# A change to a kernel

A Trainium2 kernel in Tile for eight cores. Each change is traced through the code before it is run; then its result is given, and at the end why.

## The inputs

From the reference program:

~~~python
D_MODEL = 1024
BATCH = 1
SEQ = 512
DEPTH = 1
PLE_DIM = 256
D_FF = 4 * D_MODEL
EPS = 1e-6
RET_HEADS = 4
RET_DK = 128
RET_DV = 256
RET_CHUNK = 128
RET_QK = RET_HEADS * RET_DK
RET_V = RET_HEADS * RET_DV
ATT_PATTERNS = ((128, 1), (512, 4), (2048, 16))
N_GROUPS = len(ATT_PATTERNS)
ATT_HEADS = 4
ATT_HD = 128
ATT_W = ATT_HEADS * ATT_HD
ROPE_THETA = 10000.0
N_BRANCH = 2
IN_SIZES = (RET_QK, RET_QK, RET_V, RET_V,
            N_GROUPS * ATT_W, N_GROUPS * ATT_W, N_GROUPS * ATT_W,
            N_BRANCH * D_MODEL)
D_IN = int(sum(IN_SIZES))
IN_OFFSETS = tuple(int(o) for o in np.cumsum(IN_SIZES)[:-1])
kernel_name = "hybrid_gated_retention_dilated_attn_block"
_drawn_inputs = setup_float32
def setup_float32(seed: int = 0) -> dict:
    key = jax.random.key(0)
    ks = jax.random.split(key, 20)
    f32 = jnp.float32
    def nrm(k, shape, scale):
        return jax.random.normal(k, shape, f32) * scale
    def gain(k, shape):
        return 1.0 + 0.02 * jax.random.normal(k, shape, f32)
    return {
        "x": nrm(ks[0], (BATCH, SEQ, D_MODEL), 1.0),
        "p": nrm(ks[1], (DEPTH, BATCH, SEQ, PLE_DIM), 1.0),
        "w_in": nrm(ks[2], (DEPTH, D_MODEL, D_IN), D_MODEL ** -0.5),
        "b_gate": nrm(ks[3], (DEPTH, N_BRANCH * D_MODEL), 0.01),
        "g_mix": gain(ks[4], (DEPTH, D_MODEL)),
        "q_gain": gain(ks[5], (DEPTH, N_GROUPS, ATT_HD)),
        "k_gain": gain(ks[6], (DEPTH, N_GROUPS, ATT_HD)),
        "ret_gn": gain(ks[7], (DEPTH, RET_V)),
        "w_ret_out": nrm(ks[8], (DEPTH, RET_V, D_MODEL), RET_V ** -0.5),
        "w_att_out": nrm(ks[9], (DEPTH, ATT_W, D_MODEL), ATT_W ** -0.5),
        "w_o": nrm(ks[10], (DEPTH, D_MODEL, D_MODEL), D_MODEL ** -0.5),
        "g_mlp": gain(ks[11], (DEPTH, D_MODEL)),
        "w_up": nrm(ks[12], (DEPTH, D_MODEL, D_FF), D_MODEL ** -0.5),
        "w_down": nrm(ks[13], (DEPTH, D_FF, D_MODEL), D_FF ** -0.5),
        "g_ple": gain(ks[14], (DEPTH, D_MODEL)),
        "w_ple_proj": nrm(ks[15], (DEPTH, PLE_DIM, D_MODEL), PLE_DIM ** -0.5),
        "w_ple_gate": nrm(ks[16], (DEPTH, D_MODEL, D_MODEL), D_MODEL ** -0.5),
    }
def setup_float32(seed=0):
    import zlib
    import numpy as np
    out = dict(_drawn_inputs(seed))
    spreads = {}
    factors = {'b_gate': 28.29,
     'g_mix': 4.202,
     'q_gain': 39.781,
     'k_gain': 39.525,
     'ret_gn': 21.755,
     'g_mlp': 12.223,
     'g_ple': 200.0,
     'p': 8.0,
     'w_ple_proj': 8.0,
     'w_ple_gate': 8.0}
    for name, (base, spread) in spreads.items():
        noise = np.random.default_rng([zlib.crc32(name.encode()), seed]).standard_normal(out[name].shape)
        drawn = base * np.exp(spread * noise) if base else spread * noise
        out[name] = __import__('jax').numpy.asarray(drawn.astype(out[name].dtype))
    for name, factor in factors.items():
        out[name] = (out[name] * factor).astype(out[name].dtype)
    return out
def setup_inputs():
    return {k: jnp.asarray(v).astype(jnp.bfloat16) for k, v in setup_float32(0).items()}
~~~

## The kernel

This version passes the check below. Parts that the changes do not touch are left out, as marked.

~~~python
import numpy as np
import concourse.bass as bass
from concourse import mybir
import concourse.tile as tile
BF = mybir.dt.bfloat16
F32 = mybir.dt.float32
A = mybir.ActivationFunctionType
OP = mybir.AluOpType
G8 = [list(range(8))]
EPS = 1e-6
def input_shard_spec():
    eight = ("core_a", "core_b", "hbm")
    return {
        "w_up": (None, None, eight),
        "w_down": (None, eight, None),
    }
def _slots(par):
    return [par, par + 2, 1 - par, 3 - par]
def _tables():
    import ml_dtypes
    bf = ml_dtypes.bfloat16
    t = np.arange(128)
    att_f = 10000.0 ** (-np.arange(0, 128, 2, dtype=np.float32) / 128)
    ret_f = (1.0 / (10000.0 ** np.linspace(0.0, 1.0, 64, dtype=np.float32))).astype(np.float32)
    rope = np.zeros((2, 128, 2, 4, 128), np.float32)
    masks = np.zeros((2, 128, 6, 128), np.float32)
    rmask = np.zeros((2, 128, 4, 128), np.float32)
    gam = np.zeros((8, 128, 6), np.float32)
    x = t[:, None] - t[None, :]
    for par in range(2):
        sl = _slots(par)
        for s, r in enumerate(sl):
            pos = (4 * t + r).astype(np.float32)
            for i, f in enumerate((att_f, ret_f)):
                ang = (pos[:, None] * f[None, :].astype(np.float32)).astype(np.float64)
                c, sn = np.cos(ang), np.sin(ang)
                rope[par, :, i, s] = np.concatenate([c, sn], 1)
        for i, delta in enumerate((0, -1, 1, 2 * par - 1)):
            d = 4 * x + delta
            masks[par, :, i] = np.where((d >= 0) & (d <= 128), 0, -1e30)
        masks[par, :, 4] = np.where(x >= 0, 0, -1e30)
        masks[par, :, 5] = np.where((x >= 0) & (x % 4 == 0), 0, -1e30)
        for i, delta in enumerate((-1, 0, 2 * par - 1, 0)):
            rmask[par, :, i] = (4 * x + delta >= 0).T
        for h in range(4):
            lg = np.log1p(-np.exp2(-5.0 - h))
            for b in range(2):
                gam[2 * h + par, :, b] = np.exp(lg * (4 * t + sl[b]))
            for s in range(4):
                gam[2 * h + par, :, 2 + s] = np.exp(-lg * (4 * t + sl[s])) * 128 ** -0.5
    perm = np.zeros((64, 64), np.float32)
    for q in range(64):
        par, b, t16 = q // 32, (q // 16) % 2, q % 16
        perm[4 * t16 + 2 * b + par, q] = 1
    return (rope.reshape(2, 128, -1), masks.reshape(2, 128, -1).astype(bf),
            rmask.reshape(2, 128, -1).astype(bf), gam, perm.astype(bf))
def kernel(tc, ins, outs):
    nc = tc.nc
    out = outs[0]
    rope_np, mask_np, rmask_np, gam_np, perm_np = _tables()
    rope_d = nc.inline_tensor(rope_np, name="rope_tab")
    mask_d = nc.inline_tensor(mask_np, name="mask_tab")
    rmask_d = nc.inline_tensor(rmask_np, name="rmask_tab")
    gam_d = nc.inline_tensor(gam_np, name="gam_tab")
    import ml_dtypes
    ident_d = nc.inline_tensor(np.eye(128, dtype=np.float32).astype(ml_dtypes.bfloat16), name="ident_tab")
    perm_d = nc.inline_tensor(perm_np, name="perm_tab")
    pid = nc.sync.partition_id()
    par = nc.sync.snap(pid % 2)
    hd = nc.sync.snap(pid // 2)
    from contextlib import ExitStack
    with ExitStack() as ctx:
        pool = ctx.enter_context(tc.sbuf_pool(name="main", bufs=1))
        wk = ctx.enter_context(tc.sbuf_pool(name="wk", bufs=3))
        psp = ctx.enter_context(tc.psum_pool(name="ps", bufs=1))
        def T(shape, dt, name, tag=None):
            return pool.tile(shape, dt, name=name, tag=tag or name)
        def zps(name="z"):
            return psp.tile([128, 512], F32, name=name, tag="z", bufs=4)
        def tps(name="tp"):
            return psp.tile([128, 8, 128], BF, name=name, tag="t", bufs=2)
        def sps(name="s"):
            return psp.tile([128, 1024], F32, name=name, tag="s", bufs=1)
        ld = nc.sync.dma_start
        x = ins["x"][0]
# ... lines 86 to 100 stand in the diff
        resid = [par, par + 2, 1 - par, 3 - par]
        def ld_x(s):
            ld(out=xs[s], in_=xv[:, bass.ds(resid[s], 1), :].rearrange("t o d -> t (o d)"))
        wQ = T([128, 8, 1024], BF, "wQ", "R2")
        wV = T([128, 8, 384], BF, "wV")
        wRVG = T([128, 8, 512], BF, "wRVG", "R3")
        wG = T([128, 8, 256], BF, "wG")
        def ldw(tile_, j, base, width=128, reg=None):
            reg = hd if reg is None else reg
            ld(out=tile_[:, :, j:j + width], in_=w_in[:, :, bass.ds(reg * width + base, width)])
        AQ, AK, AV, GL = 3072, 4608, 6144, 7680
        rope = T([128, 2, 4, 128], F32, "rope", "R4")
# ... lines 113 to 139 stand in the diff
        ld(out=rm4[:].rearrange("p m c -> p (m c)"), in_=rmask_d[bass.ds(par, 1), :, :].rearrange("o p f -> p (o f)"))
        gnb = T([128, 256], BF, "gnb")
        ld(out=gnb[:], in_=ins["ret_gn"][0:1, bass.ds(hd * 256, 256)].broadcast_to([128, 256]))
# ... lines 143 to 148 stand in the diff
        po = T([64, 256], BF, "po")
        ld(out=xo[:], in_=x[bass.ds(pid * 64, 64), :])
        ld(out=po[:], in_=ins["p"][0, 0][bass.ds(pid * 64, 64), :])
        wro = T([128, 8, 1024], BF, "wro")
        wao = T([128, 4, 1024], BF, "wao")
        wo = T([128, 8, 1024], BF, "wo")
        wup = T([128, 8, 512], BF, "wup")
        wdn = T([128, 4, 1024], BF, "wdn")
        def ldbig(tile_, src, n):
            v = src.rearrange("(k p) n -> p k n", p=128)
            for k in range(0, n, 2):
                ld(out=tile_[:, k:k + 2, :], in_=v[:, k:k + 2, :])
        ldbig(wro, ins["w_ret_out"][0], 8)
        ldbig(wao, ins["w_att_out"][0], 4)
        ldbig(wo, ins["w_o"][0], 8)
        epst = T([128, 1], F32, "epst")
        nc.vector.memset(epst[:], EPS)
        mhalf = T([128, 2], F32, "mhalf")
        nc.vector.memset(mhalf[:], -0.5)
        ones = T([128, 128], BF, "ones")
        nc.vector.memset(ones[:], 1.0)
        onesf = T([128, 128], F32, "onesf")
        nc.vector.memset(onesf[:], 1.0)
        nl128 = T([128, 1], F32, "nl128")
        nc.vector.memset(nl128[:], -float(np.log(128.0)))
        st = T([128, 64], F32, "st")
# ... lines 175 to 181 stand in the diff
        nc.vector.tensor_copy(gm[:], vt[:, 0, 0:8])
        hT = T([128, 8, 512], BF, "hT", "R5")
        lnm = T([128, 4], F32, "lnm")
        lnr = T([128, 4], F32, "lnr")
        rho = T([128, 4], F32, "rho")
        rho2 = T([128, 4], F32, "rho2")
        rhoh = T([128, 4], F32, "rhoh")
        identf = T([128, 128], F32, "identf")
        nc.gpsimd.tensor_copy(identf[:], ident[:])
        def x_in(s):
            tp = tps()
            for k in range(8):
                nc.tensor.transpose(tp[:, k, :], xs[s][:, k * 128:(k + 1) * 128], ident[:])
            nc.vector.tensor_tensor(hT[:, :, s * 128:(s + 1) * 128], tp[:], gm[:].unsqueeze(2).broadcast_to([128, 8, 128]), op=OP.mult)
            junk = wk.tile([128, 1024], BF, name="junk", tag="junk", bufs=1)
            nc.scalar.activation(junk[:], xs[s], A.Square, accum_out=st[:, s:s + 1])
            c = slice(s, s + 1)
            nc.scalar.activation(lnm[:, c], st[:, c], A.Ln, scale=1.0 / 1024, bias=epst[:])
            nc.scalar.activation(rho[:, c], lnm[:, c], A.Exp, scale=-0.5)
            nc.scalar.activation(rho2[:, c], lnm[:, c], A.Exp, scale=-1.0, bias=nl128[:])
            nc.gpsimd.tensor_scalar_mul(lnr[:, c], lnm[:, c], -0.5)
        def mm(z, zc, s, w, c0, n):
            for k in range(8):
                nc.tensor.matmul(z[:, zc:zc + n], hT[:, k, s * 128:(s + 1) * 128], w[:, k, c0:c0 + n],
                                 start=(k == 0), stop=(k == 7))
        ss = T([128, 4, 8], F32, "ss")
        rr = T([128, 4, 8], F32, "rr")
        gain_of = [gains[:, 1, 0, :], gains[:, 0, 0, :], gains[:, 0, 1, :], gains[:, 1, 1, :], gains[:, 0, 2, :], gains[:, 1, 2, :]]
        last_norm = [None]
        u2 = lambda ap: ap.rearrange("p j (u c) -> p j u c", u=2)
        def norm_rope(z, parts, C, S):
            n = len(parts)
            for i, (s, j) in enumerate(parts):
                junk = wk.tile([128, 128], BF, name="junk2", tag="junk", bufs=1)
                nc.scalar.activation(junk[:], z[:, i * 128:(i + 1) * 128], A.Square, accum_out=ss[:, s, j:j + 1])
            i = 0
            while i < n:
                s, j = parts[i]
                e = i
                while e < n and parts[e][0] == s:
                    e += 1
                rc_ = rr[:, s, j:j + e - i]
                nc.scalar.activation(rc_, ss[:, s, j:j + e - i], A.Ln, scale=rho2[:, s:s + 1], bias=epst[:])
                last_norm[0] = nc.scalar.activation(rc_, rc_, A.Exp, scale=-0.5, bias=lnr[:, s:s + 1])
                i = e
            qn = wk.tile([128, 3, 128], F32, name="qn", bufs=2)
            for i, (s, j) in enumerate(parts):
                nc.vector.scalar_tensor_tensor(qn[:, i, :], z[:, i * 128:(i + 1) * 128], rr[:, s, j:j + 1], gain_of[j],
# ... lines 230 to 236 stand in the diff
            qk = wk.tile([128, 3, 128], BF, name="qk")
            nc.gpsimd.tensor_tensor(qk[:, 0:n, 0:64], t1[:, 0:n, 0:64], t2[:, 0:n, 64:128], op=OP.subtract)
            nc.gpsimd.tensor_tensor(qk[:, 0:n, 64:128], t1[:, 0:n, 64:128], t2[:, 0:n, 0:64], op=OP.add)
            return qk
        def tab(i, s, n):
            c = rope[:, i, s, 0:64].unsqueeze(1).unsqueeze(1).broadcast_to([128, n, 2, 64])
            d = rope[:, i, s, 64:128].unsqueeze(1).unsqueeze(1).broadcast_to([128, n, 2, 64])
            return c, d
        def tab23(i):
            c = rope[:, i, 2:4, 0:64].unsqueeze(2).broadcast_to([128, 2, 2, 64])
            d = rope[:, i, 2:4, 64:128].unsqueeze(2).broadcast_to([128, 2, 2, 64])
            return c, d
        def tr(qk, n, *dsts):
            tp = tps()
            for i in range(n):
                nc.tensor.transpose(tp[:, i, :], qk[:, i, :], ident[:])
            for (d, a, b) in dsts:
# ... lines 254 to 288 stand in the diff
        mm(z0, 256, 0, wQ, 640, 128)
        a2 = norm_rope(z0, [(0, 3), (0, 4), (0, 5)], *tab(0, 0, 3))
        mm(z1, 256, 1, wQ, 640, 128)
        a3 = norm_rope(z1, [(1, 3), (1, 4), (1, 5)], *tab(0, 1, 3))
# ... lines 293 to 300 stand in the diff
        z23 = zps()
        z0 = zps()
# ... lines 303 to 320 stand in the diff
        send = T([128, 8, 224], BF, "send")
        def att_scores(b):
            S = sps()
            blocks = [(qkT[:, 1, b, :], (qkT[:, 0, 0, :], qkT[:, 0, 1, :], k0T[:, 0, :], k0T[:, 1, :])[s]) for s in range(4)]
            blocks.append((qkT[:, 2, b, :], qkT[:, 3, b, :]))
            blocks.append((qkT[:, 4, b, :], qkT[:, 5, b, :]))
            for i, (q, k) in enumerate(blocks):
                nc.tensor.matmul(S[:, i * 128:(i + 1) * 128], q, k, start=True, stop=False)
                nc.tensor.matmul(S[:, i * 128:(i + 1) * 128], ident[:], mask[:, MI[b][i], :], start=False, stop=True)
            m = wk.tile([128, 4], F32, name="m")
            nc.vector.tensor_reduce(m[:, 0:1], S[:, 0:768], axis=mybir.AxisListType.X, op=OP.max)
            nc.vector.tensor_scalar_mul(m[:, 1:2], m[:, 0:1], -SC)
            P = wk.tile([128, 768], BF, name="P", bufs=2)
            nc.scalar.activation(P[:], S[:, 0:768], A.Exp, bias=m[:, 1:2], scale=SC, accum_out=m[:, 2:3])
            nc.vector.reciprocal(m[:, 3:4], m[:, 2:3])
            return P, m
        def att_pt(P):
            tp = tps()
            for i in range(6):
                nc.tensor.transpose(tp[:, i, :], P[:, i * 128:(i + 1) * 128], ident[:])
            PT = wk.tile([128, 6, 128], BF, name="PT", bufs=2)
            nc.vector.tensor_copy(PT[:], tp[:, 0:6, :])
            return PT
        def att_pv(b, PT, m):
            o = zps("o")
            vs = [v[:, s, 0, :] for s in range(4)] + [v[:, b, 1, :], v[:, b, 2, :]]
# ... lines 347 to 384 stand in the diff
            nc.scalar.activation(rv[:, s, :], z[:, c0:c0 + 256], A.Copy, scale=rho[:, s:s + 1])
        def silu(z, s):
            e = wk.tile([128, 256], F32, name="e", bufs=2)
            with tc.issue_after(pre1.ins):
# ... lines 389 to 420 stand in the diff
        vt = tps("vt")
        nc.tensor.transpose(vt[:, 0, 0:26], vecs[:], ident[0:26, 0:26])
        vec = T([128, 18], F32, "vec")
        nc.vector.tensor_copy(vec[:], vt[:, 0, 8:26])
        nb = T([128, 2], F32, "nb")
        nc.gpsimd.tensor_scalar_mul(nb[:], vec[:, 16:18], 0.5)
        def gate_mm(g):
            z = zps("zg")
            for k in range(8):
                nc.tensor.matmul(z[:], wG[:, k, g * 128:(g + 1) * 128], hT[:, k, :], start=(k == 0), stop=(k == 7))
            return z
        def gate_out(z, g):
            e = wk.tile([128, 512], F32, name="eg", tag="big", bufs=4)
            nc.vector.tensor_tensor(e[:], z[:], rhob[:], op=OP.mult)
            with tc.issue_after(pre1.ins):
                t = nc.scalar.activation(e[:], e[:], A.Tanh, scale=0.5, bias=nb[:, g:g + 1])
            nc.vector.tensor_scalar(
# ... lines 438 to 463 stand in the diff
        gate_out(zg, 0)
        zg = gate_mm(1)
        for b, y in ((0, y0), (1, y1)):
            nc.vector.scalar_tensor_tensor(yo[:, b, 1:3, :].rearrange("p f c -> p (f c)"), y[:, 0:256], my[:, 2 + b:3 + b],
                                           sg[:, b, :], op0=OP.mult, op1=OP.mult)
# ... lines 469 to 474 stand in the diff
            n = cc.remote_dma_broadcast_einops(rc[:], send[:], remote_sem=sem, rearrange="R p S f -> S p R f")
            cc.wait_inc(sem, n, acquire=[rc[:]])
        wpg = T([128, 8, 1024], BF, "wpg", "R2")
        wpp = T([128, 2, 1024], BF, "wpp")
        def hold(tile_, n, on):
            nc.gpsimd.tensor_copy(tile_[:, :, 0:1], on.unsqueeze(2).broadcast_to([128, n, 1]) if n else on)
        hold(wup, 8, rc[:, 0, 0:1])
        hold(wpp, 2, rc[:, 0, 0:1])
        hold(wdn, 4, rc[:, 0, 0:1])
        ldbig(wup, ins["w_up"][0], 8)
        ldbig(wpp, ins["w_ple_proj"][0], 2)
        ldbig(wdn, ins["w_down"][0], 4)
        xoT = T([128, 8, 64], BF, "xoT")
        tp = tps()
        for k in range(8):
            nc.tensor.transpose(tp[:, k, 0:64], xo[:, k * 128:(k + 1) * 128], perm[:])
        nc.vector.tensor_copy(xoT[:], tp[:, :, 0:64])
        poT = T([128, 2, 64], BF, "poT")
        tp = tps()
        for k in range(2):
            nc.tensor.transpose(tp[:, k, 0:64], po[:, k * 128:(k + 1) * 128], perm[:])
        nc.vector.tensor_copy(poT[:], tp[:, 0:2, 0:64])
        def rhs(h, f):
            return rc[:, 2 * h:2 * h + 2, f * 32:(f + 1) * 32]
        rb = zps("rb")
        ab = zps("ab")
        for ct in range(8):
            cs = slice(ct * 128, (ct + 1) * 128)
            for k in range(8):
                nc.tensor.matmul(rb[:, ct * 64:(ct + 1) * 64], wro[:, k, cs], rhs(k // 2, 1 + k % 2), start=(k == 0), stop=(k == 7))
        for ct in range(8):
            cs = slice(ct * 128, (ct + 1) * 128)
            for k in range(4):
                nc.tensor.matmul(ab[:, ct * 64:(ct + 1) * 64], wao[:, k, cs], rhs(k, 0), start=(k == 0), stop=(k == 3))
        mix = T([128, 8, 64], BF, "mix")
        ta = wk.tile([128, 8, 64], F32, name="ta", tag="big", bufs=4)
        tb = wk.tile([128, 8, 64], F32, name="tb", tag="big", bufs=4)
        def gated(dst, ps, g):
            gv = rc[:, 4 * g:4 * g + 4, 96:224].rearrange("p R (j q) -> p R j q", j=2)
            d4 = dst[:].rearrange("p (R j) q -> p R j q", j=2)
            p4 = ps[:].rearrange("p (R j q) -> p R j q", j=2, q=64)
            nc.vector.tensor_tensor(d4[:, 0::2], p4[:, 0::2], gv[:, 0::2], op=OP.mult)
            for hf in range(2):
                nc.vector.tensor_tensor(d4[:, 1::2, :, hf * 32:hf * 32 + 32], p4[:, 1::2, :, hf * 32:hf * 32 + 32],
                                        gv[:, 1::2, :, (1 - hf) * 32:(1 - hf) * 32 + 32], op=OP.mult)
        gated(ta, rb, 0)
        gated(tb, ab, 1)
        nc.vector.tensor_tensor(mix[:], ta[:], tb[:], op=OP.add)
        wop = zps("wop")
        for ct in range(8):
            for k in range(8):
                nc.tensor.matmul(wop[:, ct * 64:(ct + 1) * 64], wo[:, k, ct * 128:(ct + 1) * 128], mix[:, k, :],
                                 start=(k == 0), stop=(k == 7))
        x1 = T([128, 8, 64], F32, "x1")
        nc.vector.tensor_tensor(x1[:].rearrange("p c t -> p (c t)"), wop[:], xoT[:].rearrange("p c t -> p (c t)"), op=OP.add)
        with tc.issue_after(last_tanh.ins):
            pre2 = nc.scalar.preload_act_table_set("natural_log_exp_and_others")
        def col_norm(src, g0, dst):
            sq = wk.tile([128, 8, 64], BF, name="sq", bufs=1)
            nc.scalar.activation(sq[:], src[:], A.Square)
            sp = zps("ssp")
            for k in range(8):
                nc.tensor.matmul(sp[:, 0:64], ones[:], sq[:, k, :], start=(k == 0), stop=(k == 7))
            r = wk.tile([128, 64], F32, name="r")
            with tc.issue_after(pre2.ins):
                last_norm[0] = rsq(r[:], sp[:, 0:64], 1024)
            xg = wk.tile([128, 8, 64], F32, name="xg", tag="big", bufs=4)
            nc.vector.tensor_tensor(xg[:], src[:], vec[:, g0:g0 + 8].unsqueeze(2).broadcast_to([128, 8, 64]), op=OP.mult)
            nc.vector.tensor_tensor(dst[:], xg[:], r[:].unsqueeze(1).broadcast_to([128, 8, 64]), op=OP.mult)
        x1n = T([128, 8, 64], BF, "x1n")
        col_norm(x1, 0, x1n)
        xg_all = T([128, 8, 8, 64], BF, "xg_all", "R1")
        with tc.collective(replica_groups=G8, shared_outs=[xg_all[:]], sems=1) as cc:
            (sem,) = cc.sems
            n = cc.remote_dma_broadcast_einops(xg_all[:].rearrange("p r c t -> p r (c t)"),
                                               x1n[:].rearrange("p c t -> p (c t)"), remote_sem=sem, repeat="R p f -> S p R f")
            cc.wait_inc(sem, n, acquire=[xg_all[:]])
        hold(wpg, 8, xg_all[:, 0, 0, 0:1])
        ldbig(wpg, ins["w_ple_gate"][0], 8)
        u = T([128, 4, 512], BF, "u")
        for f in range(4):
            z = zps()
            for k in range(8):
                nc.tensor.matmul(z[:], wup[:, k, f * 128:(f + 1) * 128], xg_all[:, :, k, :], start=(k == 0), stop=(k == 7))
            rl = wk.tile([128, 512], F32, name="rl", tag="big", bufs=4)
            nc.scalar.activation(rl[:], z[:], A.Relu)
            nc.vector.tensor_tensor(u[:, f, :], rl[:], z[:], op=OP.mult)
# ... lines 562 to 567 left out
        with tc.collective(replica_groups=G8, shared_outs=[dra[:]], sems=NP) as cc:
            for i in range(NP):
                for c in range(CP):
                    ct = i * CP + c
                    z = zps()
                    for k in range(4):
                        nc.tensor.matmul(z[:], wdn[:, k, ct * 128:(ct + 1) * 128], u[:, k, :], start=(k == 0), stop=(k == 3))
                    (nc.vector.tensor_copy if c % 2 else nc.scalar.copy)(
# ... lines 576 to 580 left out
        pj = zps("pj")
# ... lines 582 to 588 left out
        for i in range(NP):
            z = zps("dsum")
            for r in range(8):
                nc.tensor.matmul(z[:, 0:CP * 64], ident[:], drecv[i][:, r].rearrange("p c t -> p (c t)"),
                                 start=(r == 0), stop=(r == 7))
            cs = slice(i * CP, (i + 1) * CP)
            nc.vector.tensor_tensor(x2[:, cs, :].rearrange("p c t -> p (c t)"), z[:, 0:CP * 64],
                                    x1[:, cs, :].rearrange("p c t -> p (c t)"), op=OP.add)
        x2n = T([128, 8, 64], BF, "x2n")
        col_norm(x2, 8, x2n)
        x2t = wk.tile([128, 512], F32, name="x2t", tag="big", bufs=4)
        for hf in range(2):
            tpf = zps("tpf")
            for c in range(4):
                nc.tensor.transpose(tpf[0:64, c * 128:(c + 1) * 128], x2[:, hf * 4 + c, :], identf[:])
            nc.scalar.copy(x2t[hf * 64:(hf + 1) * 64, :], tpf[0:64, :])
        gp = zps("gp")
# ... lines 606 to 609 left out
        eg = wk.tile([128, 512], F32, name="egp", tag="big", bufs=4)
        with tc.issue_after(last_norm[0].ins):
            nc.scalar.preload_act_table_set("exp_and_others")
            nc.scalar.activation(eg[:], gp[:], A.Tanh, scale=0.5)
        nc.vector.scalar_tensor_tensor(eg[:], eg[:], 1.0, pjs[:], op0=OP.add, op1=OP.mult)
        ob = T([128, 512], BF, "ob")
        nc.vector.tensor_tensor(ob[:], eg[:], x2t[:], op=OP.add)
# ... lines 617 to 630 left out
~~~

## The check

Each version is built for the chip and then run in the instruction-level simulator with its race detector on. The run must end, and the outputs must be finite and agree with the reference within bounds. A version can fail by a data race, a semaphore race, a deadlock, NaN or inf, wrong values, a read of memory that it has not written, or a refusal by the build. The simulator fills memory that was never written with NaN and refuses most reads of bytes that still belong to an earlier tile. Tile gives a tile its slot at its first write; tiles of one tag take their slots in the order in which the code first writes them, while other ready work may be reordered; a deadlock over slots is found when the kernel is built. The race detector takes semaphore waits and drains, with what follows from them, as order. Queue order serves between TensorE's matmuls and transposes, except in the row-tile case below; on another engine it does not order a compute instruction's write after an earlier compute instruction's read, whatever the distance. It also counts as data races, when nothing orders them, two engines on one PSUM bank and 32-partition quadrant, reads included; two matmuls from different row tiles of one tiling mode into one bank and quadrant; and two Pool instructions in which different Q7 cores both read or both write the same 16 partitions, the cores being counted from each operand's start partition. A wait on an engine's compute instruction covers its earlier compute instructions. Most reads of SBUF or PSUM bytes last written under another tensor's name are refused, padding included.

## Change 1, to the kernel above

~~~diff
--- before.py
+++ after.py
@@ -86,15 +86,10 @@
         w_in = ins["w_in"][0].rearrange("(k p) n -> p k n", p=128)
         ident = T([128, 128], BF, "ident")
         nc.scalar.dma_start(out=ident[:], in_=ident_d[:, :])
+        pre0 = nc.scalar.preload_act_table_set("natural_log_exp_and_others")
         vecs = T([26, 128], BF, "vecs")
         nc.scalar.dma_start(out=vecs[0:8, :], in_=ins["g_mix"].rearrange("o (c p) -> (o c) p", p=128))
         gains = T([128, 2, 3, 128], BF, "gains")
-        nc.scalar.dma_start(out=gains[:, 1].rearrange("p g c -> p (g c)"),
-                            in_=ins["k_gain"].rearrange("o g c -> o (g c)").broadcast_to([128, 384]))
-        nc.scalar.dma_start(out=gains[:, 0].rearrange("p g c -> p (g c)"),
-                            in_=ins["q_gain"].rearrange("o g c -> o (g c)").broadcast_to([128, 384]))
-        nc.scalar.dma_start(out=vecs[8:16, :], in_=ins["g_mlp"].rearrange("o (c p) -> (o c) p", p=128))
-        nc.scalar.dma_start(out=vecs[16:24, :], in_=ins["g_ple"].rearrange("o (c p) -> (o c) p", p=128))
         xall = T([128, 4, 1024], BF, "xall", "R1")
         xs = [xall[:, s, :] for s in range(4)]
         xv = x.rearrange("(t r) d -> t r d", r=4)
@@ -113,27 +108,30 @@
         def ld_rope(i):
             ld(out=rope[:, i].rearrange("p s c -> p (s c)"),
                in_=rope_d[bass.ds(par, 1), :, i * 512:(i + 1) * 512].rearrange("o p f -> p (o f)"))
+        gam = T([128, 6], F32, "gam")
+        mask = T([128, 6, 128], BF, "mask")
         ld_x(0)
         ld_x(1)
         ldw(wQ, 0, AK)
         ld_x(2)
         ld_x(3)
+        ldw(wQ, 768, 512)
+        ld_rope(0)
+        for a, nm in ((1, "k_gain"), (0, "q_gain")):
+            ld(out=gains[:, a].rearrange("p g c -> p (g c)"),
+               in_=ins[nm].rearrange("o g c -> o (g c)").broadcast_to([128, 384]))
         ldw(wQ, 128, AQ)
         ldw(wQ, 256, AQ + 512)
-        ld_rope(0)
+        ld_rope(1)
+        ld(out=gam[:], in_=gam_d[bass.ds(pid, 1), :, :].rearrange("o p f -> p (o f)"))
+        ldw(wQ, 896, 0)
         ldw(wQ, 384, AK + 512)
         ldw(wQ, 512, AQ + 1024)
         ldw(wQ, 640, AK + 1024)
         ldw(wV, 0, AV)
+        ld(out=mask[:].rearrange("p m c -> p (m c)"), in_=mask_d[bass.ds(par, 1), :, :].rearrange("o p f -> p (o f)"))
         ldw(wV, 128, AV + 512)
-        mask = T([128, 6, 128], BF, "mask")
-        ld(out=mask[:].rearrange("p m c -> p (m c)"), in_=mask_d[bass.ds(par, 1), :, :].rearrange("o p f -> p (o f)"))
         ldw(wV, 256, AV + 1024)
-        gam = T([128, 6], F32, "gam")
-        ld(out=gam[:], in_=gam_d[bass.ds(pid, 1), :, :].rearrange("o p f -> p (o f)"))
-        ldw(wQ, 768, 512)
-        ld_rope(1)
-        ldw(wQ, 896, 0)
         ldw(wRVG, 0, 1024, 256)
         ldw(wRVG, 256, 2048, 256)
         rm4 = T([128, 4, 128], BF, "rm4")
@@ -143,6 +141,8 @@
         ldw(wG, 0, GL, 256, pid)
         bg = ins["b_gate"].rearrange("o (c p) -> (o c) p", p=128)
         ld(out=vecs[24:26, :], in_=bg[bass.ds(pid * 2, 2), :])
+        ld(out=vecs[8:16, :], in_=ins["g_mlp"].rearrange("o (c p) -> (o c) p", p=128))
+        ld(out=vecs[16:24, :], in_=ins["g_ple"].rearrange("o (c p) -> (o c) p", p=128))
         perm = T([64, 64], BF, "perm")
         ld(out=perm[:], in_=perm_d[:, :])
         xo = T([64, 1024], BF, "xo")
@@ -175,7 +175,14 @@
         def rsq(dst, src, n):
             nc.scalar.activation(dst, src, A.Ln, scale=1.0 / n, bias=epst[:])
             return nc.scalar.activation(dst, dst, A.Exp, scale=-0.5)
-        nc.scalar.preload_act_table_set("natural_log_exp_and_others")
+        fill = T([128, 512], BF, "fill")
+        nc.vector.memset(fill[:], 0.0)
+        def warm(n, after=None):
+            w = sps("warm")
+            with (tc.issue_after(after.ins) if after is not None else ExitStack()):
+                for i in range(n):
+                    nc.tensor.matmul(w[:, 0:512], fill[:, 0:128], fill[:], start=True, stop=True)
+        warm(8)
         vt = tps("vt")
         nc.tensor.transpose(vt[:, 0, 0:8], vecs[0:8, :], ident[0:8, 0:8])
         gm = T([128, 8], F32, "gm")
@@ -230,7 +237,7 @@
                                                op0=OP.mult, op1=OP.mult)
             t1 = wk.tile([128, 3, 128], F32, name="t1", bufs=2)
             t2 = wk.tile([128, 3, 128], F32, name="t2", bufs=2)
-            nc.gpsimd.tensor_tensor(u2(t1[:, 0:n, :]), u2(qn[:, 0:n, :]), C, op=OP.mult)
+            nc.vector.tensor_tensor(u2(t1[:, 0:n, :]), u2(qn[:, 0:n, :]), C, op=OP.mult)
             nc.vector.tensor_tensor(u2(t2[:, 0:n, :]), u2(qn[:, 0:n, :]), S, op=OP.mult)
             return rot(t1, t2, n)
         def rot(t1, t2, n):
@@ -254,35 +261,59 @@
                 nc.scalar.copy(d, tp[:, a:b, :] if b - a > 1 else tp[:, a, :])
         qkT = T([128, 6, 2, 128], BF, "qkT")
         k0T = T([128, 2, 128], BF, "k0T")
+        gamr = T([128, 6], F32, "gamr")
+        rqT = T([128, 2, 128], BF, "rqT")
+        rkT = T([128, 4, 128], BF, "rkT")
+        def ret_rope(z, parts):
+            n = len(parts)
+            t1 = wk.tile([128, 3, 128], F32, name="t1", bufs=2)
+            t2 = wk.tile([128, 3, 128], F32, name="t2", bufs=2)
+            for i, (s, g) in enumerate(parts):
+                zz = z[:, i * 128:(i + 1) * 128].rearrange("p (u c) -> p u c", u=2)
+                c = rope[:, 1, s, 0:64].unsqueeze(1).broadcast_to([128, 2, 64])
+                d = rope[:, 1, s, 64:128].unsqueeze(1).broadcast_to([128, 2, 64])
+                w2 = lambda ap: ap.rearrange("p (u c) -> p u c", u=2)
+                nc.vector.scalar_tensor_tensor(w2(t1[:, i, :]), zz, gamr[:, g:g + 1], c, op0=OP.mult, op1=OP.mult)
+                nc.vector.scalar_tensor_tensor(w2(t2[:, i, :]), zz, gamr[:, g:g + 1], d, op0=OP.mult, op1=OP.mult)
+            return rot(t1, t2, n)
         x_in(0)
         x_in(1)
         z0 = zps()
+        z1 = zps()
+        z23 = sps("z23")
         mm(z0, 0, 0, wQ, 0, 128)
         x_in(2)
-        z1 = zps()
         mm(z1, 0, 1, wQ, 0, 128)
         x_in(3)
         nc.gpsimd.tensor_scalar_mul(rhoh[:], rho[:], 0.5)
-        z23 = zps()
+        nc.gpsimd.tensor_tensor(gamr[:, 0:2], gam[:, 0:2], rho[:, 0:2], op=OP.mult)
+        nc.gpsimd.tensor_tensor(gamr[:, 2:6], gam[:, 2:6], rho[:], op=OP.mult)
         mm(z23, 0, 2, wQ, 0, 128)
         mm(z23, 128, 3, wQ, 0, 128)
-        k23 = norm_rope(z23, [(2, 0), (3, 0)], *tab23(0))
+        k23 = norm_rope(z23[:, 0:512], [(2, 0), (3, 0)], *tab23(0))
+        mm(z23, 512, 2, wQ, 768, 128)
+        mm(z23, 640, 3, wQ, 768, 128)
+        r23 = ret_rope(z23[:, 512:1024], [(2, 4), (3, 5)])
+        zr0 = zps()
+        zr1 = zps()
+        mm(zr0, 0, 0, wQ, 768, 128)
+        mm(zr1, 0, 1, wQ, 768, 128)
         mm(z0, 128, 0, wQ, 128, 128)
         mm(z1, 128, 1, wQ, 128, 128)
         mm(z0, 256, 0, wQ, 256, 128)
         a0 = norm_rope(z0, [(0, 0), (0, 1), (0, 2)], *tab(0, 0, 3))
         mm(z1, 256, 1, wQ, 256, 128)
         a1 = norm_rope(z1, [(1, 0), (1, 1), (1, 2)], *tab(0, 1, 3))
-        rps = zps("rps")
-        for s in range(4):
-            dg = wk.tile([128, 128], F32, name="dg", bufs=2)
-            nc.gpsimd.tensor_scalar_mul(dg[:], identf[:], rho[:, s:s + 1])
-            nc.tensor.matmul(rps[:, s * 128:(s + 1) * 128], onesf[:], dg[:], start=True, stop=True)
+        mm(zr0, 128, 0, wQ, 896, 128)
+        r0 = ret_rope(zr0, [(0, 2), (0, 0)])
+        mm(zr1, 128, 1, wQ, 896, 128)
+        r1 = ret_rope(zr1, [(1, 3), (1, 1)])
+        tr(k23, 2, (k0T[:], 0, 2))
         z0 = zps()
         z1 = zps()
         mm(z0, 0, 0, wQ, 384, 128)
         mm(z1, 0, 1, wQ, 384, 128)
-        tr(k23, 2, (k0T[:], 0, 2))
+        tr(r23, 2, (rkT[:, 2:4, :], 0, 2))
         mm(z0, 128, 0, wQ, 512, 128)
         mm(z1, 128, 1, wQ, 512, 128)
         tr(a0, 3, (qkT[:, 0:3, 0, :], 0, 3))
@@ -293,8 +324,6 @@
         with tc.issue_after(last_norm[0].ins):
             pre1 = nc.scalar.preload_act_table_set("exp_and_others")
         tr(a1, 3, (qkT[:, 0:3, 1, :], 0, 3))
-        rhob = T([128, 512], F32, "rhob")
-        nc.scalar.copy(rhob[:], rps[:])
         v = T([128, 4, 3, 128], BF, "v")
         def v_out(z, c0, s, n):
             nc.scalar.activation(v[:, s, 0:n, :].rearrange("p g c -> p (g c)"), z[:, c0:c0 + n * 128], A.Copy, scale=rho[:, s:s + 1])
@@ -303,18 +332,28 @@
         z1 = zps()
         mm(z23, 0, 2, wV, 0, 128)
         mm(z23, 128, 3, wV, 0, 128)
+        v_out(z23, 0, 2, 1)
+        v_out(z23, 128, 3, 1)
+        tr(r0, 2, (rkT[:, 0, :], 0, 1), (rqT[:, 0, :], 1, 2))
         mm(z0, 0, 0, wV, 0, 128)
         mm(z1, 0, 1, wV, 0, 128)
-        v_out(z23, 0, 2, 1)
-        v_out(z23, 128, 3, 1)
-        tr(a2, 3, (qkT[:, 3:6, 0, :], 0, 3))
+        tr(r1, 2, (rkT[:, 1, :], 0, 1), (rqT[:, 1, :], 1, 2))
         mm(z0, 128, 0, wV, 128, 128)
         mm(z1, 128, 1, wV, 128, 128)
-        tr(a3, 3, (qkT[:, 3:6, 1, :], 0, 3))
+        RS = sps("rs")
+        RST = T([128, 4, 256], BF, "RST")
+        rqf = rqT[:].rearrange("p b t -> p (b t)")
+        rmk = [rm4[:, 1:2, :].broadcast_to([128, 2, 128]), rm4[:, 0:2, :], rm4[:, 2:4, :], rm4[:, 0:3:2, :]]
+        for s in range(4):
+            nc.tensor.matmul(RS[:, s * 256:(s + 1) * 256], rkT[:, s, :], rqf, start=True, stop=True)
+            nc.vector.tensor_tensor(RST[:, s, :].rearrange("p (b q) -> p b q", b=2),
+                                    RS[:, s * 256:(s + 1) * 256].rearrange("p (b q) -> p b q", b=2), rmk[s], op=OP.mult)
         mm(z0, 256, 0, wV, 256, 128)
         v_out(z0, 0, 0, 3)
+        tr(a2, 3, (qkT[:, 3:6, 0, :], 0, 3))
         mm(z1, 256, 1, wV, 256, 128)
         v_out(z1, 0, 1, 3)
+        tr(a3, 3, (qkT[:, 3:6, 1, :], 0, 3))
         MI = ((0, 1, 3, 1, 4, 5), (2, 0, 2, 3, 4, 5))
         yo = T([128, 2, 3, 128], BF, "yo")
         SC = 128 ** -0.5
@@ -347,38 +386,7 @@
             for i in range(6):
                 nc.tensor.matmul(o[:, 0:128], PT[:, i, :], vs[i], start=(i == 0), stop=(i == 5))
             nc.scalar.activation(yo[:, b, 0, :], o[:, 0:128], A.Copy, scale=m[:, 3:4])
-        gamr = T([128, 6], F32, "gamr")
-        nc.gpsimd.tensor_tensor(gamr[:, 0:2], gam[:, 0:2], rho[:, 0:2], op=OP.mult)
-        nc.gpsimd.tensor_tensor(gamr[:, 2:6], gam[:, 2:6], rho[:], op=OP.mult)
-        rqT = T([128, 2, 128], BF, "rqT")
-        rkT = T([128, 4, 128], BF, "rkT")
-        def ret_rope(z, parts):
-            n = len(parts)
-            t1 = wk.tile([128, 3, 128], F32, name="t1", bufs=2)
-            t2 = wk.tile([128, 3, 128], F32, name="t2", bufs=2)
-            for i, (s, g) in enumerate(parts):
-                zz = z[:, i * 128:(i + 1) * 128].rearrange("p (u c) -> p u c", u=2)
-                c = rope[:, 1, s, 0:64].unsqueeze(1).broadcast_to([128, 2, 64])
-                d = rope[:, 1, s, 64:128].unsqueeze(1).broadcast_to([128, 2, 64])
-                w2 = lambda ap: ap.rearrange("p (u c) -> p u c", u=2)
-                nc.vector.scalar_tensor_tensor(w2(t1[:, i, :]), zz, gamr[:, g:g + 1], c, op0=OP.mult, op1=OP.mult)
-                nc.vector.scalar_tensor_tensor(w2(t2[:, i, :]), zz, gamr[:, g:g + 1], d, op0=OP.mult, op1=OP.mult)
-            return rot(t1, t2, n)
-        z23 = zps()
-        z0 = zps()
-        z1 = zps()
-        mm(z23, 0, 2, wQ, 768, 128)
-        mm(z23, 128, 3, wQ, 768, 128)
         P0, m0 = att_scores(0)
-        r23 = ret_rope(z23, [(2, 4), (3, 5)])
-        mm(z0, 0, 0, wQ, 768, 128)
-        mm(z1, 0, 1, wQ, 768, 128)
-        mm(z0, 128, 0, wQ, 896, 128)
-        r0 = ret_rope(z0, [(0, 2), (0, 0)])
-        mm(z1, 128, 1, wQ, 896, 128)
-        r1 = ret_rope(z1, [(1, 3), (1, 1)])
-        PT0 = att_pt(P0)
-        P1, m1 = att_scores(1)
         rv = T([128, 4, 256], BF, "rv")
         sg = T([128, 2, 256], F32, "sg")
         def rv_out(z, c0, s):
@@ -389,32 +397,43 @@
                 nc.scalar.activation(e[:], z[:, 256:512], A.Tanh, scale=rhoh[:, s:s + 1])
             nc.vector.scalar_tensor_tensor(e[:], e[:], 1.0, z[:, 256:512], op0=OP.add, op1=OP.mult)
             nc.gpsimd.tensor_tensor(sg[:, s, :], e[:], gnb[:], op=OP.mult)
+        my = T([128, 4], F32, "my")
+        def ret_y(b):
+            y = zps("y")
+            for s in range(4):
+                nc.tensor.matmul(y[:, 0:256], RST[:, s, b * 128:(b + 1) * 128], rv[:, s, :], start=(s == 0), stop=(s == 3))
+            junk = wk.tile([128, 256], BF, name="junk3", tag="junk", bufs=1)
+            nc.scalar.activation(junk[:], y[:, 0:256], A.Square, accum_out=my[:, b:b + 1])
+            return y
         z23 = zps()
         mm(z23, 0, 2, wRVG, 0, 256)
         rv_out(z23, 0, 2)
-        tr(r23, 2, (rkT[:, 2:4, :], 0, 2))
         mm(z23, 256, 3, wRVG, 0, 256)
         rv_out(z23, 256, 3)
-        tr(r0, 2, (rkT[:, 0, :], 0, 1), (rqT[:, 0, :], 1, 2))
-        att_pv(0, PT0, m0)
+        PT0 = att_pt(P0)
+        P1, m1 = att_scores(1)
         z0 = zps()
         z1 = zps()
         mm(z0, 0, 0, wRVG, 0, 256)
         rv_out(z0, 0, 0)
-        tr(r1, 2, (rkT[:, 1, :], 0, 1), (rqT[:, 1, :], 1, 2))
         mm(z1, 0, 1, wRVG, 0, 256)
         rv_out(z1, 0, 1)
+        att_pv(0, PT0, m0)
+        rhob = T([128, 512], F32, "rhob")
+        rps = zps("rps")
+        for s in range(4):
+            dg = wk.tile([128, 128], F32, name="dg", bufs=2)
+            nc.gpsimd.tensor_scalar_mul(dg[:], identf[:], rho[:, s:s + 1])
+            nc.tensor.matmul(rps[:, s * 128:(s + 1) * 128], onesf[:], dg[:], start=True, stop=True)
+        nc.scalar.copy(rhob[:], rps[:])
         PT1 = att_pt(P1)
+        y0 = ret_y(0)
+        y1 = ret_y(1)
+        nc.gpsimd.tensor_scalar(my[:, 2:4], my[:, 0:2], 1.0 / 256, EPS, op0=OP.mult, op1=OP.add)
+        nc.gpsimd.tensor_tensor(my[:, 2:4], my[:, 2:4], mhalf[:], op=OP.pow)
+        nc.gpsimd.tensor_tensor(my[:, 2:4], my[:, 2:4], rhoh[:, 0:2], op=OP.mult)
         mm(z0, 256, 0, wRVG, 256, 256)
         silu(z0, 0)
-        RS = sps("rs")
-        RST = T([128, 4, 256], BF, "RST")
-        rqf = rqT[:].rearrange("p b t -> p (b t)")
-        rmk = [rm4[:, 1:2, :].broadcast_to([128, 2, 128]), rm4[:, 0:2, :], rm4[:, 2:4, :], rm4[:, 0:3:2, :]]
-        for s in range(4):
-            nc.tensor.matmul(RS[:, s * 256:(s + 1) * 256], rkT[:, s, :], rqf, start=True, stop=True)
-            nc.vector.tensor_tensor(RST[:, s, :].rearrange("p (b q) -> p b q", b=2),
-                                    RS[:, s * 256:(s + 1) * 256].rearrange("p (b q) -> p b q", b=2), rmk[s], op=OP.mult)
         mm(z1, 256, 1, wRVG, 256, 256)
         silu(z1, 1)
         att_pv(1, PT1, m1)
@@ -438,26 +457,14 @@
                 send[:, :, 96 + 64 * g:160 + 64 * g].rearrange("p S (s t) -> p s S t", t=16),
                 e[:].rearrange("p (s S t) -> p s S t", s=4, t=16), 0.5, 0.5, op0=OP.mult, op1=OP.add)
             return t
+        last_tr = [None]
         def pack(b, f0, f1):
             tp = tps()
             for f in range(f0, f1):
-                nc.tensor.transpose(tp[:, f, :], yo[:, b, f, :], ident[:])
+                last_tr[0] = nc.tensor.transpose(tp[:, f, :], yo[:, b, f, :], ident[:])
             nc.vector.tensor_copy(
                 send[:, :, f0 * 32:f1 * 32].rearrange("p S (f b t) -> p b f S t", b=2, t=16)[:, b],
                 tp[:, f0:f1, :].rearrange("p f (S t) -> p f S t", t=16))
-        my = T([128, 4], F32, "my")
-        def ret_y(b):
-            y = zps("y")
-            for s in range(4):
-                nc.tensor.matmul(y[:, 0:256], RST[:, s, b * 128:(b + 1) * 128], rv[:, s, :], start=(s == 0), stop=(s == 3))
-            junk = wk.tile([128, 256], BF, name="junk3", tag="junk", bufs=1)
-            nc.scalar.activation(junk[:], y[:, 0:256], A.Square, accum_out=my[:, b:b + 1])
-            return y
-        y0 = ret_y(0)
-        y1 = ret_y(1)
-        nc.gpsimd.tensor_scalar(my[:, 2:4], my[:, 0:2], 1.0 / 256, EPS, op0=OP.mult, op1=OP.add)
-        nc.gpsimd.tensor_tensor(my[:, 2:4], my[:, 2:4], mhalf[:], op=OP.pow)
-        nc.gpsimd.tensor_tensor(my[:, 2:4], my[:, 2:4], rhoh[:, 0:2], op=OP.mult)
         zg = gate_mm(0)
         pack(0, 0, 1)
         pack(1, 0, 1)
@@ -469,6 +476,7 @@
         pack(0, 1, 3)
         pack(1, 1, 3)
         last_tanh = gate_out(zg, 1)
+        warm(11, last_tr[0])
         rc = T([128, 8, 224], BF, "rc")
         with tc.collective(replica_groups=G8, shared_outs=[rc[:]], sems=1) as cc:
             (sem,) = cc.sems
~~~

### Trace

1. The diff, hunk by hunk.
 - `pre0` table load moves up on ScalarE; the `gains` and `vecs[8:24]` DMAs leave its queue.
 - The sync queue's loads are reordered, `gam` and `mask` being allocated earlier; gains and the two vecs loads join that queue.
 - `fill` (1 KiB) and `warm` (tag "s") are new; `warm(8)` runs before `vt`.
 - In `norm_rope`, `t1` moves from Pool to VectorE.
 - `gamr`, `rqT`, `rkT`, `ret_rope` move up. `z23` becomes `sps`, both banks used. `zr0`, `zr1` are new "z" tiles. The transposes of k23, r23, a0.. are reordered.
 - `RS`/`RST` move ahead of `att_scores(0)`.
 - `my`, `ret_y`, `y0`, `y1` move ahead of the silu calls; `rhob`/`rps` move down to after `att_pv(0)`.
 - `pack` records `last_tr`; `warm(11, last_tr[0])` is added before the first collective.

2. Load order. Does any consumer lose its producer? `gm` reads `vecs[0:8]`, still loaded from ScalarE. The transpose of all 26 rows comes after the loads of 8:16, 16:24 and 24:26. `gains`, `gam`, `mask`, `rope` and `rm4` are each loaded in code ahead of their first reader, under the same tile name, and Tile derives the waits from the accesses. The loads have the same shapes as before and no cast, so sync may issue them.

3. `warm`. `fill` is wholly memset, [128,512] bf16. Each matmul has lhsT [128,128], rhs [128,512] and output 512 fp32 columns, one bank, with `start=True`. The tile is never read. `ExitStack` is imported earlier in `kernel`, and serves as an empty context when `after` is None.

4. Tag "s", one slot of two banks. First writes in code order: warm, z23, RS, S(0), S(1), warm. z23 is released by the VectorE reads in k23 and r23; RS by the four RST multiplies; each S by its max and its Exp. RS needs rkT and rqT, which come from tr(r23), tr(r0), tr(r1). None of these needs a later "s" tile, so there is no cycle here.

5. z23 contents. `mm(z23, 0..)` and `mm(z23, 128..)` fill bank 0; columns 512 and 640 lie in bank 1. The Trainium skill's PSUM page says a `first_mm` matmul clears bits only in the output's bank, and each group of eight is complete before the next starts. Could PE write bank 1 while ScalarE reads bank 0? Different banks do not collide, and Tile serializes same-bank pairs within one tensor. `z23[:, 512:1024]` is an access pattern that `ret_rope` slices to 128 and views [128,2,64], all columns written.

6. Tag "qk" has `bufs=3` (the wk default). First writes: k23, r23, a0, a1, r0, r1, a2, a3. The fourth, a1, needs k23 released, yet `tr(k23...)` stands after r1 in the code. Is that a deadlock? tr(k23) needs only k23 and a "t" slot; the x_in tiles have freed those. It is ready work that may be moved ahead. Continuing: r0 needs tr(r23), r1 needs tr(a0), a2 needs tr(a1), a3 needs tr(r0).

7. The order of "t" first writes agrees: k23, r23, a0, a1, r0, r1, a2, a3. Each transpose needs a qk that waits only on an earlier entry: a1 on k23, r0 on r23, r1 on a0, a2 on a1, a3 on r0. That closes.

8. t1/t2 have two slots: a0 waits on k23's rot, a1 on r23's, r0 on a0's, r1 on a1's (which waits on tr(k23)), a2 on r0's (tr(r23)), a3 on r1's (tr(a0)). qn has two: k23, a0, a1, a2, a3; each reuse waits on t1/t2 work above. No edge here closes a cycle.

9. Tag "z", four slots, first part: z0, z1, zr0, zr1; the next z0 and z1 can take the slots freed after the a0 and a1 PSUM reads into qn, which do not need a qk slot. tr(r23) needs no "z" slot and never waits on r0. The V tiles z23, z0, z1 can take the slots that r0's and r1's reads and a2's reads free. r1's reads need t1 from a1's rot, hence tr(k23), already reachable. The closed chain found is empty.

10. Second part: RVG z23, z0, z1, then o(0), rps, y0, y1. z0 and z1 stay open until silu. rps takes z23's slot after its two rv_out copies; y0 takes o(0)'s; y1 takes rps's after the rhob copy. Now z0, z1, y0, y1 fill all four. The silu matmuls write into z0 and z1 themselves, so no slot is asked for. After silu, o(1) takes one freed slot, gate_mm(0) another, gate_mm(1) the slot of o(1). y0 and y1 are read once `sg` and `my` exist, and both precede without any further "z" tile. y needs all four `rv` and `RST`, which are earlier.

11. Operands and names. `nc.vector.tensor_tensor` for t1 takes the same shapes as the t2 line beside it, all SBUF at partition 0. `gamr` is computed on Pool after `x_in(3)`, so all four rho columns exist. In r0, zr0 column 0 is k (wQ 768) and column 128 is q (896), matching `(0, 2), (0, 0)` and rkT/rqT. `rhob` is defined before `gate_out` is called; `my`, `mhalf`, `rhoh` and `rv` before their first use.

12. qn's readers are now both on VectorE, and so is its next writer. Can the write overtake a read? The t2 read already formed this pair, and the release of a tile depends on all its accessors, for which Tile emits semaphores.

13. Activation tables. Ln and Exp run under the first set; `pre1` follows a3's Exp, and the uses from there up to `pre2` are Copy, Square, Exp and Tanh. The Trainium skill puts exp and tanh in `exp_and_others` and calls the cheap functions filler in every set. The "junk" single slot keeps the Square passes in code order, the new place of junk3 being after a3.

14. Space grows by `fill`, 1 KiB; the total cannot be formed because tiles stand in omitted lines. `warm(11)` adds a same-engine TensorE edge after the last pack transpose, and the "s" slot is free then.

15. Forecast: no fault was traced. The riskiest new access is a1's first write to "qk", whose slot frees only by a transpose written later; that closes because `tr(k23, 2, (k0T[:], 0, 2))` depends on nothing after it. A pass is expected, with a small remainder for the slot order and the space that cannot be summed.

Verdict before the run: it passes the check (chance of passing: 84 in 100).

### Result

The version passed the check.

## Why change 1 passed

A near version read memory that it had not written, or went out of bounds:

~~~text
concourse.bass_interp.WorkerFailure: Worker process crashed during simulation: 1 (exit code 1), 2 (exit code 1), 3 (exit code 1), 4 (exit code 1), 5 (exit code 1), 6 (exit code 1), 7 (exit code 1), 8 (exit code 1)
Worker 1 raised RuntimeError: Attempt to read data for sbuf tensor rho_200 (id: 38) accessed memory that's uninitialized
(The other workers' errors are in this exception's `raised`, and on stderr.)
~~~

From that version to this one:

~~~diff
--- before.py
+++ after.py
@@ -263,6 +263,4 @@
         k0T = T([128, 2, 128], BF, "k0T")
         gamr = T([128, 6], F32, "gamr")
-        nc.gpsimd.tensor_tensor(gamr[:, 0:2], gam[:, 0:2], rho[:, 0:2], op=OP.mult)
-        nc.gpsimd.tensor_tensor(gamr[:, 2:6], gam[:, 2:6], rho[:], op=OP.mult)
         rqT = T([128, 2, 128], BF, "rqT")
         rkT = T([128, 4, 128], BF, "rkT")
~~~

The place that the near version broke is the moved `gamr` arithmetic. Both Pool lines read `rho`, and `rho` gets its bytes only one column at a time from `nc.scalar.activation(rho[:, c], lnm[:, c], A.Exp, scale=-0.5)` inside `x_in(s)`. In this version they stand after `x_in(3)`, beside the `rhoh` line, so all four columns already have a writer in code order, and Tile makes Pool wait for ScalarE. `ret_rope` first reads `gamr` after that.

The near version also had the same two lines directly after `gamr = T(...)`, before `x_in(0)`. There no earlier instruction in the code writes `rho`, so Tile has no write to order the read behind. The message names tensor `rho_200` as uninitialized. The first such line reads `rho[:, 0:2]`, the second `rho[:]`; the message names no instruction, so it does not tell which of the two was stopped. The code kept its later copies, so removing the early pair is the whole difference between the runs.

The deciding rule comes from the code and the message: a read must follow, in code order, the write that fills its bytes. Before the change, the lines stood after all the `x_in` calls, which protected them.

On a chip. No chip run of this version is shown, and a pass in the simulator leaves that open.

The trace in hindsight. The forecast was right. Step 11 decided it: "`gamr` is computed on Pool after `x_in(3)`, so all four rho columns exist", which is exactly the order the near version broke. Step 4 is incomplete in saying z23 "is released by the VectorE reads in k23 and r23": `norm_rope` also reads it with two ScalarE `A.Square` passes, for (2, 0) and (3, 0); the VectorE reads follow those through `ss` and `rr`, so its conclusion stands. Step 9 omits the same passes on z0 and z1. Step 10 is wrong that y0 and y1 "are read once `sg` and `my` exist": `ret_y` reads each with an `A.Square` pass first, and that pass makes `my`. The pass settles the doubts over the "qk", "t", "z" and "s" slots in steps 4 and 6 to 10, and the space total left open in step 14. Step 14 rested on left-out lines.

To carry over. When a block of derived-scale arithmetic is hoisted with its tiles, check that every column it reads, such as `rho` from `x_in(0)` to `x_in(3)`, is written earlier in code order than its new place.
